# State-space scan layer followed by a multi-head latent-attention layer

A Trainium2 kernel in Tile, and a series of changes to it. Each change is traced through the code, then its result is given.

The kernel normalises 1060 columns of input in three column tiles, then runs a grouped causal convolution and state-space scan, writing gated results to DRAM scratch. `phase_out`, `phase_ple` and `phase_mla_in` project them and prepare the latent keys, queries and gates; `phase_sample` and `phase_prompt` then compute the attention for the 32 sampled tokens and the 1024 prompt tokens. The tensor engine forms products from high and low `F32R` halves into PSUM banks, the scalar engine evaluates `Exp`, `Ln` and `Square`, and the vector and gpsimd engines do the elementwise work. Buffers come from pools whose tags have fixed slot counts. Tile derives waits from tile accesses, and a new tile of a full tag waits until all accessors of an older one are done.

## The inputs

The reference program's inputs, by name, type and shape:

~~~text
x_prompt: float32 [1, 1024, 1024]
x_sample: float32 [1, 32, 1024]
cache_conv: float32 [1, 1, 3, 4096]
state_ssm: float32 [1, 1, 32, 64, 128]
cache_kv_latent: float32 [1, 1, 1024, 256]
cache_k_rope: float32 [1, 1, 1024, 32]
p_prompt: float32 [2, 1, 1024, 256]
p_sample: float32 [2, 1, 32, 256]
ln_w: float32 [2, 1024]
ssd_in_w: float32 [1, 1024, 6176]
ssd_conv_w: float32 [1, 4, 4096]
ssd_conv_b: float32 [1, 4096]
ssd_dt_bias: float32 [1, 32]
ssd_A_log: float32 [1, 32]
ssd_D: float32 [1, 32]
ssd_norm_w: float32 [1, 2048]
ssd_out_w: float32 [1, 2048, 1024]
mla_in_w: float32 [1, 1024, 1696]
mla_q_a_norm: float32 [1, 384]
mla_q_b_w: float32 [1, 384, 1536]
mla_kv_a_norm: float32 [1, 256]
mla_kv_b_w: float32 [1, 256, 2048]
mla_q_nope_norm: float32 [1, 64]
mla_q_rope_norm: float32 [1, 32]
mla_k_nope_norm: float32 [1, 64]
mla_k_rope_norm: float32 [1, 32]
mla_out_w: float32 [1, 1024, 1024]
ple_up_w: float32 [2, 256, 1024]
ple_norm_w: float32 [2, 1024]
ple_gate_w: float32 [2, 1024, 1024]
~~~

## The kernel

This version passes the check below. Parts that the changes do not touch are left out, as marked.

~~~python
import itertools
import math
from contextlib import ExitStack
import numpy as np
import concourse.bass as bass
import concourse.tile as tile
from concourse import mybir
F32 = mybir.dt.float32
F32R = mybir.dt.float32r
AF = mybir.ActivationFunctionType
ALU = mybir.AluOpType
AX = mybir.AxisListType
EPS = 1e-6
BIG = 2.0 ** 100
P = 128
T1 = 1060
RAWB = 6
TILES1 = [(0, 384), (384, 384), (768, 292)]
SMP1 = 1028
T = 1056
HB = [(0, 528), (528, 528)]
SCALE = 96.0 ** -0.5
def _pv_layout():
    off, table = 0, {}
    for name, n in (
        ("lnw0", 8), ("lnw1", 8), ("plen0", 8), ("plen1", 8), ("cw", 128), ("cb", 32),
        ("cache", 96), ("D", 16), ("snw", 16), ("qan", 3), ("kvan", 2), ("qn", 1), ("qr", 1),
        ("qrs", 1), ("kn", 1), ("krn", 1), ("krs", 1), ("dtb", 1), ("alog", 1),
    ):
        table[name] = (off, n)
        off += n
    return table, off
PV, NPV = _pv_layout()
def layout(inp):
    f = lambda a: np.ascontiguousarray(np.asarray(a), dtype=np.float32)
    g = {k: np.asarray(v) for k, v in inp.items()}
    A = {}
# ... lines 38 to 48 left out
    def put(name, a):
        o, n = PV[name]
        a = np.asarray(a)
        pv[: a.shape[0], o : o + n] = a.reshape(a.shape[0], n)
# ... lines 53 to 67 left out
    put("qn", np.tile(g["mla_q_nope_norm"][0], 2)[:, None])
    put("kn", np.tile(g["mla_k_nope_norm"][0], 2)[:, None])
    swap = lambda v: np.concatenate([v[16:], v[:16]])
    put("qr", np.tile(g["mla_q_rope_norm"][0], 4)[:, None])
    put("qrs", np.tile(swap(g["mla_q_rope_norm"][0]), 4)[:, None])
# ... lines 73 to 99 left out
    A["wq32"] = f(np.tile(wq[None], (32, 1)))
# ... lines 101 to 113 left out
    A["cosT"] = f(np.tile(cT, (4, 1)))
    A["sinT"] = f(np.tile(sT, (4, 1)))
# ... lines 116 to 129 left out
OUTS = {
# ... lines 131 to 138 left out
def bc_last(ap, n):
    return ap.unsqueeze(len(ap.shape)).to_broadcast(list(ap.shape) + [n])
def bc_mid(ap, n):
    return ap.unsqueeze(1).to_broadcast([ap.shape[0], n, ap.shape[1]])
def rsqrt(nc, c, out, ps, scale, eps):
    nc.scalar.activation(out, ps, AF.Ln, bias=eps, scale=scale)
    nc.scalar.activation(out, out, AF.Exp, scale=-0.5)
def sigmoid(nc, out, x):
    nc.scalar.activation(out, x, AF.Exp, scale=-1.0)
    nc.vector.tensor_scalar(out, out, 1e30, None, op0=ALU.min)
    nc.scalar.activation(out, out, AF.Ln, bias=1.0)
    nc.scalar.activation(out, out, AF.Exp, scale=-1.0)
def load_weight(c, src, nk, m, scale=None):
    nc = c.nc
    raw = c.wp.tile([P, nk, m], F32, tag="wraw", name="wraw")
    nc.sync.dma_start(raw, src)
    if scale is not None:
        ws = c.wp.tile([P, nk, m], F32, tag="wraw", name="wsc")
        nc.gpsimd.tensor_tensor(ws, raw, bc_last(scale, m), op=ALU.mult)
        raw = ws
    wh = c.wp.tile([P, nk, m], F32R, tag="wh", name="wh")
    wl = c.wp.tile([P, nk, m], F32R, tag="wl", name="wl")
    nc.scalar.activation(wh, raw, AF.Copy)
    nc.gpsimd.tensor_tensor(wl, raw, wh.bitcast(F32), op=ALU.subtract)
    return wh, wl
def gemm(c, ps, w, acts, sl, m=P, first=True, last=True):
    wh, wl = w
    n = len(acts)
    for k, (ah, al) in enumerate(acts):
        a, b = ah[:, sl], al[:, sl]
        for i, (ww, aa) in enumerate(((wh, a), (wh, b), (wl, a))):
            c.nc.tensor.matmul(ps, ww[:, k, :m], aa, start=first and k == 0 and i == 0, stop=last and k == n - 1 and i == 2)
def split(c, h, l, x, eng_h=None, eng_l=None):
    nc = c.nc
    (eng_h or (lambda o, i: nc.scalar.activation(o, i, AF.Copy)))(h, x)
    (eng_l or nc.vector).tensor_tensor(l, x, h.bitcast(F32), op=ALU.subtract)
def pvc(c, name, i=0, n=1, rows=P):
    o, _ = PV[name]
    return c.pv[:rows, o + i : o + i + n]
def phase_ssd(c, ctx):
    nc, tc, I, O = c.nc, c.tc, c.I, c.O
    es = ExitStack()
    hnp = es.enter_context(tc.tile_pool(name="hn", bufs=1))
    hn = []
    mm = es.enter_context(tc.tile_pool(name="ps_mm", bufs=3, space=bass.MemoryType.PSUM))
    pt = es.enter_context(tc.tile_pool(name="ps_tr", bufs=2, space=bass.MemoryType.PSUM))
    py = es.enter_context(tc.tile_pool(name="ps_y", bufs=1, space=bass.MemoryType.PSUM))
    pst = es.enter_context(tc.tile_pool(name="ps_st", bufs=1, space=bass.MemoryType.PSUM))
    pn = es.enter_context(tc.tile_pool(name="ps_n", bufs=1, space=bass.MemoryType.PSUM))
    for j in range(3):
        hh, hl = [], []
        for k in range(8):
            hh.append(hnp.tile([P, TILES1[j][1]], F32R, tag=f"hh{j}", name=f"hh{j}_{k}", bufs=8))
            hl.append(hnp.tile([P, TILES1[j][1]], F32R, tag=f"hl{j}", name=f"hl{j}_{k}", bufs=8))
        hn.append((hh, hl))
    with tc.tile_pool(name="xin", bufs=2) as xp:
        for j, (o, n) in enumerate(TILES1):
            xt = xp.tile([P, 8, n], F32, tag="xt", name=f"xt{j}")
            for q in range(4):
                nc.sync.dma_start(xt[:, 2 * q : 2 * q + 2, :], I["xT"][:, 2 * q : 2 * q + 2, o : o + n])
            sq = xp.tile([P, 8, n], F32, tag="sq", name=f"sq{j}", bufs=1)
            nc.scalar.activation(sq[:, 0:4], xt[:, 0:4], AF.Square)
            nc.scalar.activation(sq[:, 4:8], xt[:, 4:8], AF.Square)
            ss = xp.tile([P, n], F32, tag="ss", name=f"ss{j}")
            nc.vector.tensor_reduce(ss, sq.rearrange("p k n -> p n k"), axis=AX.X, op=ALU.add)
            ps = pn.tile([P, 512], F32, tag="n", name=f"psn{j}")
            nc.tensor.matmul(ps[:, :n], c.ones, ss, start=True, stop=True)
            r = xp.tile([P, n], F32, tag="r", name=f"r{j}")
            rsqrt(nc, c, r, ps[:, :n], 1.0 / 1024, c.eps)
            for k in range(8):
                hf = xp.tile([P, n], F32, tag="hf", name=f"hf{j}_{k}")
                nc.vector.scalar_tensor_tensor(hf, xt[:, k], pvc(c, "lnw0", k), r, op0=ALU.mult, op1=ALU.mult)
                hh, hl = hn[j][0][k], hn[j][1][k]
                nc.scalar.activation(hh, hf, AF.Copy)
                (nc.vector if k % 2 else nc.gpsimd).tensor_tensor(hl, hf, hh.bitcast(F32), op=ALU.subtract)
    def mblock(wsrc, m, evac):
        w = load_weight(c, wsrc, 8, m)
        for j, (o, n) in enumerate(TILES1):
            ps = mm.tile([P, 512], F32, tag="mm", name="mm")
            acts = list(zip(hn[j][0], hn[j][1]))
            gemm(c, ps[:m, :n], w, acts, slice(0, n), m)
            evac(j, o, n, ps[:m, :n])
    kp = es.enter_context(tc.tile_pool(name="keep", bufs=1))
    tokT = kp.tile([P, 9, 96], F32, name="tokT")
    cd_all = kp.tile([P, 32, 9], F32, name="cd_all")
    conv_c = kp.tile([P, 32, 2, 3], F32, name="conv_c")
    if c.ngroups < 8:
        nc.gpsimd.memset(conv_c, 0.0)
    acs_d = c.dp.tile([32, T1], F32, name="acs_d")
    ea_d = c.dp.tile([32, T1], F32, name="ea_d")
    cd_d = c.dp.tile([32, 9], F32, name="cd_d")
    with tc.tile_pool(name="dt", bufs=1) as dp:
        def t(name):
            return dp.tile([32, T1], F32, name=name, tag=name)
        xr = t("xr")
        mblock(I["dtW"], 32, lambda j, o, n, ps: nc.scalar.activation(
            xr[:, o : o + n], ps, AF.Identity, bias=pvc(c, "dtb", rows=32)))
        e, w, w2, pp = t("e"), t("w"), t("w2"), t("pp")
        nc.scalar.activation(e, xr, AF.Abs)
        nc.scalar.activation(e, e, AF.Exp, scale=-1.0)
        nc.vector.tensor_scalar(w, e, 2.0, None, op0=ALU.add)
        nc.vector.reciprocal(w, w)
        nc.vector.tensor_tensor(w, w, e, op=ALU.mult)
        nc.vector.tensor_tensor(w2, w, w, op=ALU.mult)
        nc.vector.tensor_scalar(pp, w2, 1.0 / 17, None, op0=ALU.mult)
        for d in (15, 13, 11, 9, 7, 5, 3):
            nc.vector.scalar_tensor_tensor(pp, pp, 1.0 / d, w2, op0=ALU.add, op1=ALU.mult)
        nc.vector.scalar_tensor_tensor(pp, pp, 1.0, w, op0=ALU.add, op1=ALU.mult)
        nc.vector.tensor_scalar(xr, xr, 0.0, None, op0=ALU.max)
        stk = dp.tile([96, T1], F32, name="stk", tag="stk")
        dtv = stk[0:32]
        nc.vector.scalar_tensor_tensor(dtv, pp, 2.0, xr, op0=ALU.mult, op1=ALU.add)
        aneg = dp.tile([32, 1], F32, name="aneg", tag="aneg")
        nc.scalar.activation(aneg, pvc(c, "alog", rows=32), AF.Exp)
        nc.vector.tensor_scalar(aneg, aneg, -1.0, None, op0=ALU.mult)
        nc.vector.tensor_scalar(w, dtv, aneg, None, op0=ALU.mult)
# ... lines 255 to 263 left out
        cdt = dp.tile([32, 9], F32, name="cdt", tag="cdt")
        nc.vector.tensor_copy(cdt[:, 0:8], e[:, 127:1024:128])
        nc.vector.tensor_copy(cdt[:, 8:9], e[:, T1 - 1 : T1])
        nc.gpsimd.dma_start(cd_d, cdt)
        nc.gpsimd.dma_start(cd_all, cd_d.partition_broadcast(P))
        nc.vector.tensor_copy(stk[32:64], acs)
        w3 = w2
        nc.vector.tensor_tensor(
            w3[:, 0:1024].rearrange("p (a b) -> p a b", b=128),
            bc_last(acs[:, 127:1024:128], 128),
            acs[:, 0:1024].rearrange("p (a b) -> p a b", b=128), op=ALU.subtract)
        nc.vector.tensor_tensor(w3[:, SMP1:], acs[:, T1 - 1 : T1].to_broadcast([32, 32]), acs[:, SMP1:], op=ALU.subtract)
        nc.vector.memset(w3[:, 1024:SMP1], 0.0)
        nc.scalar.activation(w3, w3, AF.Exp)
        nc.vector.tensor_tensor(stk[64:96], w3, dtv, op=ALU.mult)
        for ch in range(9):
            o, L = (ch * 128, 128) if ch < 8 else (SMP1, 32)
            ps = pn.tile([P, 512], F32, tag="n", name="pstk")
            nc.tensor.transpose(ps[:L, :96], stk[:, o : o + L], c.ident[:96, :96])
            nc.vector.tensor_copy(tokT[:L, ch], ps[:L, :96])
    wk = es.enter_context(tc.tile_pool(name="work", bufs=1))
    def raw_block(wsrc):
        raw = kp.tile([P, 3 + T1], F32, tag="raw", name="raw", bufs=RAWB)
        def ev(j, o, n, ps):
            nc.scalar.activation(raw[:, 3 + o : 3 + o + n], ps, AF.Copy)
        mblock(wsrc, P, ev)
        return raw
    def conv_block(wsrc, b):
        raw = raw_block(wsrc)
        nc.gpsimd.memset(raw[:, 0:3], 0.0)
        nc.gpsimd.tensor_copy(raw[:, SMP1 : SMP1 + 3], pvc(c, "cache", 3 * b, 3))
        nc.gpsimd.tensor_copy(conv_c[:, b, 0], raw[:, 1024:1027])
        nc.gpsimd.tensor_copy(conv_c[:, b, 1], raw[:, T1 : T1 + 3])
        xh = kp.tile([P, T1], F32, tag="cx", name="cx", bufs=6)
        nc.scalar.activation(xh, raw[:, 0:T1], AF.Identity, scale=pvc(c, "cw", 4 * b), bias=pvc(c, "cb", b))
        for k in (1, 2, 3):
            nc.vector.scalar_tensor_tensor(xh, raw[:, k : k + T1], pvc(c, "cw", 4 * b + k), xh, op0=ALU.mult, op1=ALU.add)
        th = raw[:, 0:T1]
        sigmoid(nc, th, xh)
        nc.vector.tensor_tensor(xh, th, xh, op=ALU.mult)
        return xh
    def gate(g, b, S):
        z = raw_block(I["inW"][6 * g + 4 + b])[:, 3:]
        th = kp.tile([P, 3 + T1], F32, tag="raw", name="zs", bufs=RAWB)[:, 3:]
        sigmoid(nc, th, z)
        nc.gpsimd.tensor_tensor(z, th, z, op=ALU.mult)
        for j, (o, n) in enumerate(TILES1):
            yb = S["y"][j][:, b, :n]
            nc.gpsimd.tensor_tensor(yb, yb, z[:, o : o + n], op=ALU.mult)
    def scan_group(g, S):
        hT = None
        ys = S["y"] = []
        for j in range(3):
            y = wk.tile([P, 2, 384], F32, tag="y", name=f"y{j}", bufs=6)
            ys.append(y)
        nc.gpsimd.memset(ys[2][:, :, 256:260], 0.0)
        for ch in range(9):
# ... lines 321 to 324 left out
            if ch == 8:
                nc.scalar.dma_start(O["ssm_o"][0][:, 256 * g : 256 * g + 256], hT)
                hT = wk.tile([P, 256], F32, tag="hT", name="hT0", bufs=3)
                nc.sync.dma_start(hT, I["h0T"][:, 256 * g : 256 * g + 256])
            ab = wk.tile([P, 4, 128], F32, tag="ab", name="ab", bufs=2)
            nc.sync.dma_start(ab[:L, :, :L], acs_d[4 * g : 4 * g + 4, cs].partition_broadcast(L))
            eb = wk.tile([P, 2, 128], F32, tag="eb", name="eb", bufs=2)
            for hf in range(2):
                nc.sync.dma_start(eb[64 * hf : 64 * hf + 64, :, :L], ea_d[4 * g + hf : 4 * g + 4 : 2, cs].partition_broadcast(64))
            tr = pt.tile([P, 512], F32, tag="tr", name="tr")
# ... lines 335 to 339 left out
            xd = wk.tile([P, 256], F32, tag="xd", name="xd", bufs=2)
            xe = wk.tile([P, 256], F32, tag="xe", name="xe", bufs=2)
            bt = wk.tile([P, 128], F32, tag="bt", name="bt", bufs=2)
            cbm = wk.tile([P, 128], F32, tag="cbm", name="cbm", bufs=2)
# ... lines 344 to 348 left out
            dm = wk.tile([P, 4, 128], F32, tag="dm", name="dm", bufs=2)
            for h in range(4):
                nc.vector.tensor_scalar(dm[:L, h, :L], ab[:L, h, :L], tokT[:L, ch, 32 + 4 * g + h : 33 + 4 * g + h], 0.0, op0=ALU.subtract, op1=ALU.min)
            ex = wk.tile([P, 4, 128], F32, tag="ex", name="ex", bufs=2)
            nc.scalar.activation(ex[:L, :, :L], dm[:L, :, :L], AF.Exp)
            nc.vector.tensor_tensor(ex[:L, :, :L], ex[:L, :, :L], bc_mid(cbm[:L, :L], 4), op=ALU.mult)
            yp = py.tile([P, 2, 2, 128], F32, tag="y", name="yp")
# ... lines 356 to 361 left out
            st = pst.tile([P, 512], F32, tag="st", name="st")
            nc.tensor.matmul(st[:, :256], bt[:L], xe[:L], start=True, stop=True)
            hN = wk.tile([P, 256], F32, tag="hT", name="hT", bufs=3)
            if hT is None:
                nc.vector.tensor_copy(hN, st[:, :256])
            else:
                hm = wk.tile([P, 256], F32, tag="hm", name="hm")
# ... lines 369 to 374 left out
            else:
                t1 = wk.tile([P, 2, 128], F32, tag="t1", name="t1")
# ... lines 377 to 385 left out
    def finish(g, S, j):
        o, n = TILES1[j]
        y = S["y"][j]
        sq = wk.tile([P, 2, 384], F32, tag="sq", name="ysq")
        nc.scalar.activation(sq[:, :, :n], y[:, :, :n], AF.Square)
        ss = wk.tile([P, 384], F32, tag="yss", name="yss")
        nc.gpsimd.tensor_tensor(ss[:, :n], sq[:, 0, :n], sq[:, 1, :n], op=ALU.add)
        ps = pn.tile([P, 512], F32, tag="n", name="psy")
        nc.tensor.matmul(ps[:, :n], c.ones, ss[:, :n], start=True, stop=True)
        r = wk.tile([P, 384], F32, tag="yr", name="yr")
        rsqrt(nc, c, r[:, :n], ps[:, :n], 1.0 / 256, c.eps)
        for b in range(2):
            yb = y[:, b, :n]
            nc.vector.scalar_tensor_tensor(yb, yb, pvc(c, "snw", 2 * g + b), r[:, :n], op0=ALU.mult, op1=ALU.mult)
            np_ = min(n, 1024 - o)
            nc.sync.dma_start(c.y_d[2 * g + b][:, o : o + np_], yb[:, :np_])
            if j == 2:
                nc.sync.dma_start(c.y_d[2 * g + b][:, 1024:], yb[:, 260:292])
    Ss = [{} for _ in range(9)]
    def bc_blocks(g):
        Ss[g]["B"] = conv_block(I["inW"][6 * g], 16 + g)
        Ss[g]["C"] = conv_block(I["inW"][6 * g + 1], 24 + g)
    def x_block(g, b):
        Ss[g].setdefault("x", []).append(conv_block(I["inW"][6 * g + 2 + b], 2 * g + b))
    G = c.ngroups
    bc_blocks(0)
    x_block(0, 0)
    x_block(0, 1)
    for g in range(G):
        scan_group(g, Ss[g])
        if g + 1 < G:
            bc_blocks(g + 1)
        if g:
            gate(g - 1, 0, Ss[g - 1])
            gate(g - 1, 1, Ss[g - 1])
        if g + 1 < G:
            x_block(g + 1, 0)
        else:
            gate(g, 0, Ss[g])
        if g:
            for j in range(3):
# ... lines 427 to 435 left out
def pair(ap, n=264):
    return ap.rearrange("p (a n) -> p a n", a=2)
def mm2(c, name):
    return c.ps.tile([P, 2, 512], F32, tag="mm2", name=name, bufs=3)
def gemm2(c, ps, w, acts, kofs=0, nk=None, m=P, first=True, last=True):
    for a in range(2):
        gemm(c, ps[:m, a, :264], w, acts, slice(264 * a, 264 * a + 264), m, first, last)
def sumsq(c, pool, x, acc, first, wt=None):
    nc = c.nc
    if first:
        nc.scalar.activation(acc, x, AF.Square)
    else:
        sq = wt("sq") if wt else pool.tile([P, 528], F32, tag="sq", name="sq", bufs=2)
        nc.scalar.activation(sq, x, AF.Square)
        nc.gpsimd.tensor_tensor(acc, acc, sq, op=ALU.add)
def norm_r(c, pool, acc, n, tag):
    nc = c.nc
    ps = c.ps.tile([P, 2, 512], F32, tag="n2", name="n2", bufs=1)
    for a in range(2):
        nc.tensor.matmul(ps[:, a, :264], c.ones, acc[:, 264 * a : 264 * a + 264], start=True, stop=True)
    r = pool.tile([P, 528], F32, tag=tag, name=tag, bufs=2)
    rsqrt(nc, c, pair(r), ps[:, :, :264], 1.0 / n, c.eps)
    return r
def phase_out(c, src_d, W, nkb, res, hpool, tmp, ypool, half_done):
    nc = c.nc
    hs, rs = [], []
    for hf, (o, n) in enumerate(HB):
        acts = []
        for k in range(nkb):
            raw = ypool.tile([P, 528], F32, tag="yraw", name="yraw", bufs=3)
            nc.sync.dma_start(raw, src_d[k][:, o : o + n])
            yh = ypool.tile([P, 528], F32R, tag="yh", name="yh", bufs=c.ybufs)
            yl = ypool.tile([P, 528], F32R, tag="yl", name="yl", bufs=c.ybufs)
            split(c, yh, yl, raw)
            acts.append((yh, yl))
        row = []
        acc = tmp.tile([P, 528], F32, tag="acc", name="acc", bufs=2)
        for m in range(8):
            ps = mm2(c, "pso")
            for u in range(nkb // 8):
                w = load_weight(c, W[m][:, 8 * u : 8 * u + 8], 8, P)
                gemm2(c, ps, w, acts[8 * u : 8 * u + 8], first=u == 0, last=u == nkb // 8 - 1)
            xr = ypool.tile([P, 528], F32, tag="xres", name="xres", bufs=2)
            nc.sync.dma_start(xr, res[m][:, o : o + n])
            h = ypool.tile([P, 528], F32, tag="hf", name="hf", bufs=2)
            nc.vector.tensor_tensor(pair(h), ps[:, :, :264], pair(xr), op=ALU.add)
            hh = hpool.tile([P, 528], F32R, tag="hH", name="hH", bufs=16)
            hl = hpool.tile([P, 528], F32R, tag="hL", name="hL", bufs=16)
            split(c, hh, hl, h)
            sumsq(c, tmp, h, acc, m == 0)
            row.append((hh, hl))
        hs.append(row)
        rs.append(norm_r(c, tmp, acc, 1024, "r"))
    return hs, rs
def phase_ple(c, i, hs, rs, tmp, ppool, emit):
    nc, I = c.nc, c.I
    pact = []
    for hf, (o, n) in enumerate(HB):
        row = []
        for k in range(2):
            raw = ppool.tile([P, 528], F32, tag="praw", name="praw", bufs=1)
            nc.sync.dma_start(raw, I[f"pT{i}"][:, k, o : o + n])
            ph = ppool.tile([P, 528], F32R, tag="pH", name="pH", bufs=4)
            pl = ppool.tile([P, 528], F32R, tag="pL", name="pL", bufs=4)
# ... lines 500 to 502 left out
    for m in range(8):
        wu = load_weight(c, I[f"upW{i}"][m], 2, P)
        wg = load_weight(c, I[f"gateW{i}"][m], 8, P, scale=pvc(c, f"plen{i}", 0, 8))
        for hf in range(2):
            pu = mm2(c, "pu")
            gemm2(c, pu, wu, pact[hf])
            u = ppool.tile([P, 528], F32, tag="u", name="u", bufs=3)
# ... lines 510 to 512 left out
            t1 = ppool.tile([P, 528], F32, tag="t1", name="t1", bufs=2)
# ... lines 514 to 516 left out
            hr = ppool.tile([P, 528], F32, tag="hr", name="hr", bufs=1)
# ... lines 518 to 521 left out
def phase_mla_in(c, h1s, r1, tmp, st):
    nc, tc, I, O = c.nc, c.tc, c.I, c.O
    def wt(name):
        return tmp.tile([P, 528], F32, tag="w", name=name, bufs=12)
    def mblock(wsrc, m, evac):
        w = load_weight(c, wsrc, 8, m, scale=pvc(c, "lnw1", 0, 8))
        for hf in range(2):
            ps = mm2(c, "psi")
            gemm2(c, ps, w, h1s[hf], m=m)
            evac(hf, ps[:m, :, :264])
    def latent(nblk, wofs, n, wname, done):
        raws = [[None] * nblk for _ in range(2)]
        accs = [None, None]
        for b in range(nblk):
            def ev(hf, ps, b=b):
                raw = wt("lraw")
                nc.vector.tensor_tensor(pair(raw), ps, pair(r1[hf]), op=ALU.mult)
                if b == 0:
                    accs[hf] = tmp.tile([P, 528], F32, tag="acc", name="acc", bufs=2)
                sumsq(c, tmp, raw, accs[hf], b == 0, wt)
                raws[hf][b] = raw
# ... lines 543 to 549 left out
    def split_to(pairs, cols, x, xs):
        h, l = pairs
        hv, lv = h[:, cols], l[:, cols]
        nc.scalar.activation(hv, x[:, xs], AF.Copy)
        nc.vector.tensor_tensor(lv, x[:, xs], hv.bitcast(F32), op=ALU.subtract)
    def kv_done(b, hf, x):
        o = 528 * hf
        nc.sync.dma_start(O["lat_o"][b, :, o : o + 528], x)
        n = 528 if hf == 0 else 496
        split_to(st.latp[b], slice(o, o + n), x, slice(0, n))
        if hf == 1:
            split_to(st.lats[b], slice(1024, 1056), x, slice(496, 528))
            nc.gpsimd.tensor_copy(st.latn[:, b], x[:, 496:528])
    latent(2, 0, 256, "kvan", kv_done)
    def ev_kr(hf, ps):
# ... lines 565 to 571 left out
        pn = c.ps.tile([P, 2, 512], F32, tag="n2", name="n2", bufs=1)
# ... lines 573 to 578 left out
        nc.vector.scalar_tensor_tensor(sink, kswp, pvc(c, "krs", rows=32), sink, op0=ALU.mult, op1=ALU.mult)
        nc.vector.tensor_tensor(cosk, cosk, sink, op=ALU.add)
        nc.vector.tensor_tensor(cosk, cosk, krr, op=ALU.mult)
        nc.sync.dma_start(O["kr_o"][:, cs], cosk)
        nc.sync.dma_start(c.kr_d[0][:, cs], cosk)
    mblock(I["krW"], 32, ev_kr)
    def qa_done(b, hf, x):
        split_to(st.qan[b], slice(528 * hf, 528 * hf + 528), x, slice(0, 528))
        if hf == 1:
            nc.gpsimd.tensor_copy(st.qanf[:, b], x[:, 496:528])
    latent(3, 2, 384, "qan", qa_done)
    for b in range(8):
        def ev(hf, ps, b=b):
            gh = wt("gh")
            nc.vector.tensor_tensor(pair(gh), ps, pair(r1[hf]), op=ALU.mult)
            th = wt("gt")
            sigmoid(nc, th, gh)
            nc.vector.tensor_tensor(gh, th, gh, op=ALU.mult)
            nc.sync.dma_start(c.sg_d[b][:, 528 * hf : 528 * hf + 528], gh)
        mblock(I["miW"][5 + b], P, ev)
def head_sq(c, ps, n, pool=None):
    sq = (pool or c.pre).tile([P, 352 if pool else 512], F32, tag="hsq", name="hsq", bufs=2)
    c.nc.scalar.activation(sq[:, :n], ps, AF.Square)
    return sq
def head_norm(c, ps, sq, w, n, bd, x=None):
    nc = c.nc
    pn = c.ps.tile([P, 512], F32, tag="mm", name="hn", bufs=2)
    nc.tensor.matmul(pn[:, :n], bd[0], sq[:, :n], start=True, stop=True)
    r = c.pre.tile([P, 512], F32, tag="hr_", name="hr_", bufs=2)
    rsqrt(nc, c, r[:, :n], pn[:, :n], 1.0 / bd[1], c.eps)
    if x is None:
        x = c.pre.tile([P, 512], F32, tag="hx", name="hx", bufs=4)
    nc.vector.scalar_tensor_tensor(x[:, :n], ps, w, r[:, :n], op0=ALU.mult, op1=ALU.mult)
    return x
def parts(par):
    return slice(64 * par, 64 * par + 64)
def rope_rows(par, i=0):
    o = 32 * i + (64 if par == 0 else 0)
    return slice(o, o + 32)
def gap_rows(par, i=0):
    return rope_rows(par, 1 - i)
KEYB = 4
def phase_sample(c, st, ahead):
    nc, tc, I, O = c.nc, c.tc, c.I, c.O
    es = ExitStack()
    sp = es.enter_context(tc.tile_pool(name="smp", bufs=1, reuse_waits="tile"))
    NA = 352
    def bank(name, tag="mm"):
        return c.ps.tile([P, 512], F32, tag=tag, name=name, bufs=2)
    units, kt = [], {}
    def key_gemm(p, a):
        if a == 0:
            kt[p] = (
                sp.tile([P, T], F32R, tag="kh", name=f"skh{p}", bufs=KEYB),
                sp.tile([P, T], F32R, tag="kl", name=f"skl{p}", bufs=KEYB),
                load_weight(c, I["kW"][p], 2, P),
            )
        ps = bank("psk", "s1")
        gemm(c, ps[:, :NA], kt[p][2], st.lats, slice(NA * a, NA * a + NA))
        units.append((p, a, ps, head_sq(c, ps[:, :NA], NA, sp)))
    def key_norm():
        p, a, ps, sq = units.pop(0)
        cols = slice(NA * a, NA * a + NA)
        x = sp.tile([P, NA], F32, tag="hx", name="hx", bufs=2)
        head_norm(c, ps[:, :NA], sq, pvc(c, "kn"), NA, (c.bd64, 64), x=x)
        h, l = kt[p][0], kt[p][1]
        nc.scalar.activation(h[:, cols], x, AF.Copy)
        nc.vector.tensor_tensor(l[:, cols], x, h[:, cols].bitcast(F32), op=ALU.subtract)
    todo = [(p, a) for p in range(8) for a in range(3)]
    def unit():
        if todo:
            key_gemm(*todo.pop(0))
        if len(units) > 1 or (units and not todo):
            key_norm()
    krn = sp.tile([96, T], F32, tag="t3", name="krs_")
    krs = sp.tile([96, T], F32R, name="krst")
# ... lines 655 to 657 left out
    latt = sp.tile([P, 9, 256], F32, name="latt")
    nc.sync.dma_start(latt[:, 0:8], I["latt"])
    unit()
    unit()
    nc.scalar.activation(krs, krn, AF.Copy)
    nc.vector.tensor_tensor(krs[64:96], krn[64:96], krs[64:96].bitcast(F32), op=ALU.subtract)
    qs = sp.tile([32, 16, 96], F32, tag="t1", name="qs")
    qsf = qs.rearrange("p h d -> p (h d)")
    for v in range(6):
        w = sp.tile([P, 3, 256], F32, tag="qw", name="qw", bufs=2)
# ... lines 668 to 674 left out
    sq = sp.tile([32, 16, 96], F32, tag="t2", name="sqq")
    nc.scalar.activation(sq, qs, AF.Square)
    rr = sp.tile([32, 2, 16], F32, name="rr")
# ... lines 678 to 681 left out
    wq = sp.tile([32, 96], F32, name="wq")
    nc.sync.dma_start(wq, I["wq32"])
    cs = sp.tile([32, 64], F32, name="cs")
# ... lines 685 to 687 left out
    t = sp.tile([32, 16, 32], F32, name="qt")
# ... lines 689 to 691 left out
    q3 = sp.tile([32, 16, 3, 32], F32, tag="t2", name="q3")
    for i in range(3):
        nc.vector.tensor_tensor(q3[:, :, i], qs[:, :, 64:96], t, op=ALU.add)
    qn = sp.tile([32, 16, 64], F32, tag="t3", name="qn")
# ... lines 696 to 699 left out
    qrt = sp.tile([96, 512], F32R, name="qrt")
# ... lines 701 to 705 left out
    qnt = [[sp.tile([P, 4, 64 * b + 64], F32R, name=f"qnt{b}{i}") for i in range(2)] for b in range(2)]
# ... lines 707 to 724 left out
    def scores(g):
        pss = [c.ps.tile([P, 512], F32, tag=t, name="pss", bufs=2)[:, :NA] for t in ("o", "o", "st")]
        mx = sp.tile([P, 12], F32, tag="mx", name="mx", bufs=2)
        pp = sp.tile([P, 3, NA], F32, tag="t2", name="pp")
# ... lines 729 to 745 left out
    def output(g, pp, mx):
        ppf = pp.rearrange("p a n -> p (a n)")
        pt = sp.tile([P, 9, 128], F32, tag="t1", name="pt")
        wv = sp.tile([P, 2, 256], F32, tag="wv", name="wv", bufs=2)
        nc.sync.dma_start(wv, I["vW"][g])
        sg = sp.tile([P, 2, 32], F32, tag="sgs", name="sgs", bufs=2)
        for b in range(2):
            nc.sync.dma_start(sg[:, b], c.sg_d[2 * g + b][:, 1024:1056])
        for q0, nt in ((0, 4), (4, 4), (8, 1)):
            L = 128 if nt == 4 else 32
# ... lines 756 to 764 left out
        for t in range(9):
            L = 128 if t < 8 else 32
            nc.tensor.matmul(po[:, :256], pt[:L, t], latt[:L, t], start=t == 0, stop=t == 8)
        un = sp.tile([P, 256], F32, tag="un", name="un")
# ... lines 769 to 773 left out
        ut = sp.tile([P, 256], F32, tag="ut", name="ut")
# ... lines 775 to 781 left out
        os_ = sp.tile([P, 2, 32], F32, tag="os", name="os", bufs=2)
# ... lines 783 to 800 left out
ST_PIECES = [
# ... lines 802 to 804 left out
H_ACT = (1, 4, 7, 10)
L_ENG = ("vector", "gpsimd")
V32 = (0, 3, 7)
class Prompt:
    def __init__(self, c, st):
        self.c, self.st, self.x = c, st, {}
    def rope_block(self, g):
        c, nc, I = self.c, self.c.nc, self.c.I
        w = load_weight(c, I["qrW"][g], 3, P)
        fq = c.pre.tile([P, 1024], F32, tag="ropf", name="ropf")
        sw = c.pre.tile([P, 1024], F32, tag="rops", name="rops")
        for a in range(2):
            cols = slice(512 * a, 512 * a + 512)
            ps = c.ps.tile([P, 512], F32, tag="mm", name="psr", bufs=2)
# ... lines 819 to 825 left out
        for a in range(2):
            cols = slice(512 * a, 512 * a + 512)
            wc = c.pre.tile([P, 512], F32, tag="wcos", name="wcos")
            ws = c.pre.tile([P, 512], F32, tag="wsin", name="wsin")
# ... lines 830 to 838 left out
    def prep(self, p):
        c, I = self.c, self.c.I
        self.x[p] = out = []
        for wsrc, nk, acts, wn in ((I["qnW"][p], 3, self.st.qan, "qn"), (I["kW"][p], 2, self.st.latp, "kn")):
            w = load_weight(c, wsrc, nk, P)
            for a in range(2):
                ps = c.ps.tile([P, 512], F32, tag="mm", name="psqk", bufs=2)
                gemm(c, ps, w, acts, slice(512 * a, 512 * a + 512))
                out.append(head_norm(c, ps, head_sq(c, ps, 512), pvc(c, wn), 512, (c.bd64, 64)))
                yield
def run(*gens):
    for g in gens:
        for _ in g:
            pass
def phase_prompt(c, st, pr):
    nc, tc, I, O = c.nc, c.tc, c.I, c.O
    es = ExitStack()
    ap_ = es.enter_context(tc.tile_pool(name="att", bufs=1, reuse_waits="tile"))
    krt = ap_.tile([P, 1024], F32, tag="op", name="krt")
# ... lines 858 to 860 left out
    def operands(i):
        qk = {}
        for nm in ("qh", "ql", "kh", "kl"):
            qk[nm] = [ap_.tile([P, 1024], F32R, name=f"{nm}{i}{par}") for par in range(2)]
# ... lines 865 to 890 left out
    def values(g):
        out = []
        wv = load_weight(c, I["vW"][g], 2, 256)
        for t in range(8):
            ps = c.ps.tile([P, 512], F32, tag="mm", name="psv", bufs=2)
# ... lines 896 to 901 left out
            if t in V32:
                vf = ap_.tile([P, 2, 3, 64], F32, tag="vf", name="vf", bufs=len(V32))
# ... lines 904 to 907 left out
            vh = ap_.tile([P, 2, 3, 64], F32R, tag="vh", name="vh", bufs=8 - len(V32))
            vl = ap_.tile([P, 2, 3, 64], F32R, tag="vl", name="vl", bufs=8 - len(V32))
            nc.gpsimd.memset(vh[:, :, 1].bitcast(F32), 1.0)
            nc.gpsimd.memset(vl[:, :, 1].bitcast(F32), 0.0)
            vd = vh[:, :, 0::2]
            nc.scalar.activation(vd, pv_, AF.Copy)
            nc.vector.tensor_tensor(vl[:, :, 0::2], pv_, vd.bitcast(F32), op=ALU.subtract)
            out.append((vh, vl))
        return out
    def row_max(i, par):
        qk = bufs[i]
        qh, ql, kh, kl = (qk[n][par] for n in ("qh", "ql", "kh", "kl"))
        mrow = gap_rows(par, i).start + 10
        mx = ap_.tile([P, 16], F32, tag="mx", name="mx", bufs=2)
        for b in range(8):
            n = max(256, 128 * (b + 1))
            ng, w = (1, n) if n <= 512 else (2, n // 2)
            for a in range(ng):
                ps = c.ps.tile([P, 512], F32, tag="s1", name="s1", bufs=2)
                nc.tensor.matmul(ps[:, :w], qh[:, 128 * b : 128 * b + 128], kh[:, a * w : a * w + w], start=True, stop=True)
                col = b if b < 4 else 2 * b + a
                nc.vector.tensor_reduce(mx[:, col : col + 1], ps[:, : (w if b else 128)], axis=AX.X, op=ALU.max)
        nc.vector.tensor_reduce(mx[:, 4:8], mx[:, 8:16].rearrange("p (a b) -> p a b", b=2), axis=AX.X, op=ALU.max)
        pm = c.ps.tile([P, 512], F32, tag="s1", name="pm", bufs=2)
        nc.tensor.transpose(pm[:8, :128], mx[:, 0:8], c.ident)
        mr = ap_.tile([8, 128], F32R, tag="mr", name="mr", bufs=2)
        nc.scalar.activation(mr, pm[:8, :128], AF.Copy, scale=-1.0)
        nc.gpsimd.dma_start(ql[mrow : mrow + 1, :], mr)
    def head(vt, i, par, opair):
        qk = bufs[i]
        qh, ql, kh, kl = (qk[n][par] for n in ("qh", "ql", "kh", "kl"))
        po = [c.ps.tile([P, 512], F32, tag="o", name="o", bufs=2) for _ in range(2)]
        for idx, (j, q0, n) in enumerate(ST_PIECES):
            ps = c.ps.tile([P, 512], F32, tag="st", name="st", bufs=2)
            ks = slice(128 * j, 128 * j + 128)
            q = slice(q0, q0 + n)
            for t, (a_, b_) in enumerate(((kh, qh), (kh, ql), (kl, qh))):
                nc.tensor.matmul(ps[:, :n], a_[:, ks], b_[:, q], start=t == 0, stop=t == 2)
            pf = ap_.tile([P, 512], F32, tag="pf", name="pf", bufs=3)
            if j not in V32:
                ph = ap_.tile([P, 512], F32R, tag="ph", name="ph", bufs=3)
                pl = ap_.tile([P, 512], F32R, tag="pl", name="pl", bufs=2)
# ... lines 950 to 970 left out
        for a in range(2):
            rec = ap_.tile([P, 512], F32, tag="rec", name="rec")
# ... lines 973 to 982 left out
    for p in range(8):
# ... lines 984 to 991 left out
        opair = ap_.tile([P, 1024], F32, tag="op", name="op")
        sg = ap_.tile([P, 1024], F32, tag="sg", name="sg")
# ... lines 994 to 1005 left out
def build(tc, nc, I, O, dbg=None, ngroups=8, upto=9):
# ... lines 1007 to 1010 left out
    with ctx:
        cp = ctx.enter_context(tc.tile_pool(name="const", bufs=1))
        c.wp = ctx.enter_context(tc.tile_pool(name="wts", bufs=2))
        c.dp = ctx.enter_context(tc.tile_pool(name="dscr", bufs=1, space=bass.MemoryType.DRAM))
        def scratch(name, shape):
            return [c.dp.tile(shape[1:], F32, name=f"{name}{i}") for i in range(shape[0])]
# ... lines 1017 to 1021 left out
        c.pv = cp.tile([P, NPV], F32, name="pv")
        nc.sync.dma_start(c.pv, I["pv"])
        cst = cp.tile([P, 3, P], F32, name="cst")
        nc.sync.dma_start(cst, I["cst"])
        c.ident, c.ones, c.tri = cst[:, 0], cst[:, 1], cst[:, 2]
        bd = cp.tile([P, 2, P], F32, name="bd")
        nc.sync.dma_start(bd, I["bd"])
        c.bd64, c.bd32 = bd[:, 0], bd[:, 1]
        c.eps = cp.tile([P, 1], F32, name="eps")
# ... lines 1031 to 1033 left out
        if upto < 2:
            return
        opened = []
        def stop():
            for e in reversed(opened):
                e.close()
        def pool(name, side="left", **kw):
            e = ExitStack()
            opened.append(e)
            return e.enter_context(tc.tile_pool(name=name, bufs=1, side=side, reuse_waits="tile", **kw)), e
        c.ps, ps_es = pool("psA", space=bass.MemoryType.PSUM)
        hp, hp_es = pool("hp", "right")
        tmp, tmp_es = pool("tmpA")
        yp, yp_es = pool("yp")
        c.ybufs = 16
        hs, rs = phase_out(c, c.y_d, I["outW"], 16, I["xres"], hp, tmp, yp, None)
        yp_es.close()
        h1p, h1_es = pool("h1p")
        pp, pp_es = pool("pp")
        h1s = [[None] * 8 for _ in range(2)]
        accs = [None, None]
        def emit0(m, hf, h1):
            nc.sync.dma_start(c.h1_d[m][:, 528 * hf : 528 * hf + 528], h1)
            hh = h1p.tile([P, 528], F32R, tag="hH", name="h1H", bufs=16)
            hl = h1p.tile([P, 528], F32R, tag="hL", name="h1L", bufs=16)
            split(c, hh, hl, h1)
            h1s[hf][m] = (hh, hl)
            if m == 0:
                accs[hf] = tmp.tile([P, 528], F32, tag="acc", name="acc1", bufs=2)
            sumsq(c, tmp, h1, accs[hf], m == 0)
        phase_ple(c, 0, hs, rs, tmp, pp, emit0)
        if upto < 3:
            return stop()
        pp_es.close()
        hp_es.close()
        mp, mp_es = pool("mp", "right")
        st = Ctx()
        st.qan = [(mp.tile([P, T], F32R, name=f"qanH{k}"), mp.tile([P, T], F32R, name=f"qanL{k}")) for k in range(3)]
        st.latp = [(mp.tile([P, 1024], F32R, name=f"lpH{k}"), mp.tile([P, 1024], F32R, name=f"lpL{k}")) for k in range(2)]
        sp_, sp_es = pool("lats", "right")
        st.lats = [(sp_.tile([P, T], F32R, name=f"lsH{k}"), sp_.tile([P, T], F32R, name=f"lsL{k}")) for k in range(2)]
        st.latn = sp_.tile([P, 2, 32], F32, name="latn")
        st.qanf = sp_.tile([P, 3, 32], F32, name="qanf")
        mt, mt_es = pool("mt", "right")
        r1 = [norm_r(c, mt, accs[hf], 1024, "r1") for hf in range(2)]
        for k in range(2):
            for a in range(2):
                raw = mt.tile([P, 528], F32, tag="w", name="lc", bufs=12)[:, :512]
# ... lines 1082 to 1088 left out
        ps_es.close()
        c.ps, ps_es = pool("psB", space=bass.MemoryType.PSUM)
        c.pre, pre_es = pool("pre")
        pr = Prompt(c, st)
        phase_sample(c, st, itertools.chain(pr.prep(0), pr.rope_block(0)))
# ... lines 1094 to 1098 left out
        if upto < 4:
            return stop()
        c.ps, ps_es = pool("psD", space=bass.MemoryType.PSUM)
        hp, hp_es = pool("hp2", "right")
        tmp, tmp_es = pool("tmpD")
        yp, yp_es = pool("op")
        c.ybufs = 16
        hs, rs = phase_out(c, c.o_d, I["oW"], 8, c.h1_d, hp, tmp, yp, None)
        yp_es.close()
        pp, pp_es = pool("pp2")
        phase_ple(c, 1, hs, rs, tmp, pp, lambda m, hf, h1: nc.sync.dma_start(
            O["y_o"][m, :, 528 * hf : 528 * hf + 528], h1))
        pp_es.close()
# ... lines 1112 to 1114 left out
def kernel(**inputs):
    import concourse.bacc as _bacc
    from concourse.bass_utils import run_bass_kernel_spmd as _run
    nc = _bacc.Bacc("TRN2", target_bir_lowering=False, num_devices=1)
    arrays = {f"in_{k}": v for k, v in layout(inputs).items()}
    I = {k[3:]: nc.dram_tensor(k, v.shape, mybir.dt.from_np(v.dtype), kind="ExternalInput").ap() for k, v in arrays.items()}
    O = {k: nc.dram_tensor(f"out_{k}", s, F32, kind="ExternalOutput").ap() for k, s in OUTS.items()}
    with tile.TileContext(nc, schedule_with_timeline_sim=True) as tc:
        build(tc, nc, I, O)
    r = _run(nc, [arrays], core_ids=[0]).results[0]
# ... lines 1125 to 1136 left out
~~~

## The check

Each version is built for the chip and then run in the instruction-level simulator with its race detector on. The run must end, and the outputs must be finite and agree with the reference within bounds. A version can fail by a data race (a PSUM bank conflict among them), a semaphore race, a deadlock, NaN or inf, wrong values, a read of memory that it has not written, or a refusal by the build. The simulator fills memory that was never written with NaN and refuses most reads of bytes that still belong to an earlier tile. Tile gives a tile its slot at its first write; tiles of one tag take their slots in the order in which the code first writes them, while other ready work may be reordered; a deadlock over slots is found when the kernel is built.

## Change 1, to the kernel above

~~~diff
--- before.py
+++ after.py
@@ -196,13 +196,14 @@
             xt = xp.tile([P, 8, n], F32, tag="xt", name=f"xt{j}")
             for q in range(4):
                 nc.sync.dma_start(xt[:, 2 * q : 2 * q + 2, :], I["xT"][:, 2 * q : 2 * q + 2, o : o + n])
-            sq = xp.tile([P, 8, n], F32, tag="sq", name=f"sq{j}", bufs=1)
-            nc.scalar.activation(sq[:, 0:4], xt[:, 0:4], AF.Square)
-            nc.scalar.activation(sq[:, 4:8], xt[:, 4:8], AF.Square)
-            ss = xp.tile([P, n], F32, tag="ss", name=f"ss{j}")
-            nc.vector.tensor_reduce(ss, sq.rearrange("p k n -> p n k"), axis=AX.X, op=ALU.add)
             ps = pn.tile([P, 512], F32, tag="n", name=f"psn{j}")
-            nc.tensor.matmul(ps[:, :n], c.ones, ss, start=True, stop=True)
+            for k in range(8):
+                sq = xp.tile([P, n], F32, tag="sq", name=f"sq{j}_{k}", bufs=4)
+                if k % 3 == 2:
+                    nc.gpsimd.tensor_tensor(sq, xt[:, k], xt[:, k], op=ALU.mult)
+                else:
+                    nc.scalar.activation(sq, xt[:, k], AF.Square)
+                nc.tensor.matmul(ps[:, :n], c.ones, sq, start=k == 0, stop=k == 7)
             r = xp.tile([P, n], F32, tag="r", name=f"r{j}")
             rsqrt(nc, c, r, ps[:, :n], 1.0 / 1024, c.eps)
             for k in range(8):
~~~

The change replaces the one-shot square, `tensor_reduce` and single matmul of the first norm with eight per-block squares, shared between the scalar and gpsimd engines, that eight matmuls sum in `ps`. Two things are to be checked: whether the eight matmuls into `ps` form one accumulation group started only at `k == 0`, and whether each of the four `sq` slots is rewritten only after its matmul has read it.

`ps` is `[P, 512]` F32, 2048 bytes, one bank, from `pn` with `bufs=1`. The five PSUM pools of `phase_ssd` hold 3 + 2 + 1 + 1 + 1 = 8 banks, so no other live tile shares it. All eight matmuls write `ps[:, :n]` and are ordered as writers of one tile. The Trainium skill's page "PSUM — Partial Sum Buffer" says that a starting matmul clears the written-bits of its bank and overwrites, and later ones add where the bits are set. `start=k == 0` does the first once and k = 1 to 7 add, so `Ln` reads a sum over 8 × 128 = 1024 rows, matching `1.0 / 1024`.

Each column tile writes eight `sq` tiles into four slots: k = 2 and 5 on gpsimd, the other six on scalar. Tile k + 4 takes its slot once the matmul that read the older tile is done. That matmul needs only its own `sq`, `c.ones` and `ps`, and `ps` is freed by the previous column tile's `Ln`. No wait points forward. The slots take 4 × 1536 = 6144 bytes, where one `sq` took 12,288.

Verdict: it passes the check.

Result: the version passed the check.

## Change 2, to the kernel above

~~~diff
--- before.py
+++ after.py
@@ -633,9 +633,9 @@
                 sp.tile([P, T], F32R, tag="kl", name=f"skl{p}", bufs=KEYB),
                 load_weight(c, I["kW"][p], 2, P),
             )
-        ps = bank("psk", "s1")
+        ps = bank("psk")
         gemm(c, ps[:, :NA], kt[p][2], st.lats, slice(NA * a, NA * a + NA))
-        units.append((p, a, ps, head_sq(c, ps[:, :NA], NA, sp)))
+        units.append((p, a, ps, head_sq(c, ps[:, :NA], NA)))
     def key_norm():
         p, a, ps, sq = units.pop(0)
         cols = slice(NA * a, NA * a + NA)
@@ -928,7 +928,7 @@
                 col = b if b < 4 else 2 * b + a
                 nc.vector.tensor_reduce(mx[:, col : col + 1], ps[:, : (w if b else 128)], axis=AX.X, op=ALU.max)
         nc.vector.tensor_reduce(mx[:, 4:8], mx[:, 8:16].rearrange("p (a b) -> p a b", b=2), axis=AX.X, op=ALU.max)
-        pm = c.ps.tile([P, 512], F32, tag="s1", name="pm", bufs=2)
+        pm = c.ps.tile([P, 512], F32, tag="mm", name="pm", bufs=2)
         nc.tensor.transpose(pm[:8, :128], mx[:, 0:8], c.ident)
         mr = ap_.tile([8, 128], F32R, tag="mr", name="mr", bufs=2)
         nc.scalar.activation(mr, pm[:8, :128], AF.Copy, scale=-1.0)
~~~

The change moves `psk` and `pm` from tag "s1" to tag "mm" and takes the squares of `key_gemm` from `c.pre` instead of `sp`. Two things are to be checked: whether `head_norm` can get a "mm" slot for `hn` while `units` holds `psk` tiles, and whether the two `hsq` slots in `c.pre` serve both `units` and `Prompt.prep` without a circular wait.

Tag "mm" of `psB` has two slots. While `todo` lasts, `unit()` calls `key_gemm` first and `key_norm` only when `units` holds two entries. The two adjacent `unit()` calls therefore first write "mm" in this order: `psk` for (0, 0), `psk` for (0, 1), then `hn`. The Square in `head_sq` is not the last reader of a `psk`; the `scalar_tensor_tensor` of `head_norm` is.

So `hn` is the third tile for two slots. The slot of (0, 0) is freed by that `scalar_tensor_tensor`, which needs `r`, whose `Ln` reads `hn`. The slot of (0, 1) is freed only by the next `key_norm`, whose own `hn` is also on "mm" and is first written later. Both slots wait on `hn`, and `hn` waits on a slot.

The two `hsq` slots are filled by the same two Squares and are freed when the matmul into `pn` reads them. `prep` consumes its own `sq` in `head_norm` before `yield`, so `hsq` alone closes no circle. With `hn` stuck, neither slot is freed. `pm` lies later, in `phase_prompt`.

Verdict: it deadlocks.

Result: the version deadlocked.

~~~text
DeadlockException: Deadlock detected!
Tile wh_14146 (needed by I-14148, InstActivation from kernel.py::161) is waiting for a slot of tag 'wh' (without tag= or offset=, a tile's tag is its name) of pool 'wts' (bufs=2); all of that tag's slots are held by wh_14051, wh_14112.
Tile wcos_15092 (needed by I-15094, InstDMACopy from kernel.py::830) is waiting for a slot of tag 'wcos' (without tag= or offset=, a tile's tag is its name) of pool 'pre' (bufs=1); all of that tag's slots are held by wcos_15085.
Tile wsin_15093 (needed by I-15095, InstDMACopy from kernel.py::831) is waiting for a slot of tag 'wsin' (without tag= or offset=, a tile's tag is its name) of pool 'pre' (bufs=1); all of that tag's slots are held by wsin_15086.
[cut]
~~~

## Change 3, on top of change 1

~~~diff
--- before.py
+++ after.py
@@ -191,7 +191,8 @@
             hh.append(hnp.tile([P, TILES1[j][1]], F32R, tag=f"hh{j}", name=f"hh{j}_{k}", bufs=8))
             hl.append(hnp.tile([P, TILES1[j][1]], F32R, tag=f"hl{j}", name=f"hl{j}_{k}", bufs=8))
         hn.append((hh, hl))
-    with tc.tile_pool(name="xin", bufs=2) as xp:
+    kp = es.enter_context(tc.tile_pool(name="keep", bufs=1))
+    with tc.tile_pool(name="xin", bufs=2, side="right") as xp:
         for j, (o, n) in enumerate(TILES1):
             xt = xp.tile([P, 8, n], F32, tag="xt", name=f"xt{j}")
             for q in range(4):
@@ -207,19 +208,25 @@
             r = xp.tile([P, n], F32, tag="r", name=f"r{j}")
             rsqrt(nc, c, r, ps[:, :n], 1.0 / 1024, c.eps)
             for k in range(8):
-                hf = xp.tile([P, n], F32, tag="hf", name=f"hf{j}_{k}")
+                hf = xp.tile([P, n], F32, tag="hf", name=f"hf{j}_{k}", bufs=3)
                 nc.vector.scalar_tensor_tensor(hf, xt[:, k], pvc(c, "lnw0", k), r, op0=ALU.mult, op1=ALU.mult)
                 hh, hl = hn[j][0][k], hn[j][1][k]
                 nc.scalar.activation(hh, hf, AF.Copy)
-                (nc.vector if k % 2 else nc.gpsimd).tensor_tensor(hl, hf, hh.bitcast(F32), op=ALU.subtract)
-    def mblock(wsrc, m, evac):
-        w = load_weight(c, wsrc, 8, m)
+                (nc.vector if k % 3 == 1 else nc.gpsimd).tensor_tensor(hl, hf, hh.bitcast(F32), op=ALU.subtract)
+    def mblock(*blocks):
+        ws = [load_weight(c, wsrc, 8, m) for wsrc, m, _ in blocks]
         for j, (o, n) in enumerate(TILES1):
-            ps = mm.tile([P, 512], F32, tag="mm", name="mm")
-            acts = list(zip(hn[j][0], hn[j][1]))
-            gemm(c, ps[:m, :n], w, acts, slice(0, n), m)
-            evac(j, o, n, ps[:m, :n])
-    kp = es.enter_context(tc.tile_pool(name="keep", bufs=1))
+            for w, (_, m, evac) in zip(ws, blocks):
+                ps = mm.tile([P, 512], F32, tag="mm", name="mm")
+                acts = list(zip(hn[j][0], hn[j][1]))
+                gemm(c, ps[:m, :n], w, acts, slice(0, n), m)
+                evac(j, o, n, ps[:m, :n])
+    def raw_block(wsrc, *with_):
+        raw = kp.tile([P, 3 + T1], F32, tag="raw", name="raw", bufs=RAWB)
+        def ev(j, o, n, ps):
+            nc.scalar.activation(raw[:, 3 + o : 3 + o + n], ps, AF.Copy)
+        mblock(*with_, (wsrc, P, ev))
+        return raw
     tokT = kp.tile([P, 9, 96], F32, name="tokT")
     cd_all = kp.tile([P, 32, 9], F32, name="cd_all")
     conv_c = kp.tile([P, 32, 2, 3], F32, name="conv_c")
@@ -232,8 +239,8 @@
         def t(name):
             return dp.tile([32, T1], F32, name=name, tag=name)
         xr = t("xr")
-        mblock(I["dtW"], 32, lambda j, o, n, ps: nc.scalar.activation(
-            xr[:, o : o + n], ps, AF.Identity, bias=pvc(c, "dtb", rows=32)))
+        first = raw_block(I["inW"][0], (I["dtW"], 32, lambda j, o, n, ps: nc.scalar.activation(
+            xr[:, o : o + n], ps, AF.Identity, bias=pvc(c, "dtb", rows=32))))
         e, w, w2, pp = t("e"), t("w"), t("w2"), t("pp")
         nc.scalar.activation(e, xr, AF.Abs)
         nc.scalar.activation(e, e, AF.Exp, scale=-1.0)
@@ -283,14 +290,8 @@
             nc.tensor.transpose(ps[:L, :96], stk[:, o : o + L], c.ident[:96, :96])
             nc.vector.tensor_copy(tokT[:L, ch], ps[:L, :96])
     wk = es.enter_context(tc.tile_pool(name="work", bufs=1))
-    def raw_block(wsrc):
-        raw = kp.tile([P, 3 + T1], F32, tag="raw", name="raw", bufs=RAWB)
-        def ev(j, o, n, ps):
-            nc.scalar.activation(raw[:, 3 + o : 3 + o + n], ps, AF.Copy)
-        mblock(wsrc, P, ev)
-        return raw
-    def conv_block(wsrc, b):
-        raw = raw_block(wsrc)
+    def conv_block(wsrc, b, raw=None):
+        raw = raw or raw_block(wsrc)
         nc.gpsimd.memset(raw[:, 0:3], 0.0)
         nc.gpsimd.tensor_copy(raw[:, SMP1 : SMP1 + 3], pvc(c, "cache", 3 * b, 3))
         nc.gpsimd.tensor_copy(conv_c[:, b, 0], raw[:, 1024:1027])
@@ -404,7 +405,7 @@
                 nc.sync.dma_start(c.y_d[2 * g + b][:, 1024:], yb[:, 260:292])
     Ss = [{} for _ in range(9)]
     def bc_blocks(g):
-        Ss[g]["B"] = conv_block(I["inW"][6 * g], 16 + g)
+        Ss[g]["B"] = conv_block(I["inW"][6 * g], 16 + g, None if g else first)
         Ss[g]["C"] = conv_block(I["inW"][6 * g + 1], 24 + g)
     def x_block(g, b):
         Ss[g].setdefault("x", []).append(conv_block(I["inW"][6 * g + 2 + b], 2 * g + b))
@@ -463,7 +464,7 @@
     for hf, (o, n) in enumerate(HB):
         acts = []
         for k in range(nkb):
-            raw = ypool.tile([P, 528], F32, tag="yraw", name="yraw", bufs=3)
+            raw = ypool.tile([P, 528], F32, tag="yraw", name="yraw", bufs=5)
             nc.sync.dma_start(raw, src_d[k][:, o : o + n])
             yh = ypool.tile([P, 528], F32R, tag="yh", name="yh", bufs=c.ybufs)
             yl = ypool.tile([P, 528], F32R, tag="yl", name="yl", bufs=c.ybufs)
@@ -1046,7 +1047,7 @@
         hp, hp_es = pool("hp", "right")
         tmp, tmp_es = pool("tmpA")
         yp, yp_es = pool("yp")
-        c.ybufs = 16
+        c.ybufs = 18
         hs, rs = phase_out(c, c.y_d, I["outW"], 16, I["xres"], hp, tmp, yp, None)
         yp_es.close()
         h1p, h1_es = pool("h1p")
@@ -1103,7 +1104,7 @@
         hp, hp_es = pool("hp2", "right")
         tmp, tmp_es = pool("tmpD")
         yp, yp_es = pool("op")
-        c.ybufs = 16
+        c.ybufs = 18
         hs, rs = phase_out(c, c.o_d, I["oW"], 8, c.h1_d, hp, tmp, yp, None)
         yp_es.close()
         pp, pp_es = pool("pp2")
~~~

The change lets `mblock` run several weight blocks per column tile, computes the first `raw` block beside `dtW`, opens `keep` before a right-side `xin`, and enlarges several buffer counts. Two things are to be checked: whether the two weights held through the `mblock` loop fit the two slots of "wraw", "wh" and "wl", and whether `hn`, `keep` and `xin` fit in SBUF together.

`load_weight` without `scale` writes one "wraw", one "wh" and one "wl" tile, and `c.wp` has `bufs=2`. Only the call that makes `first` passes two blocks, `dtW` and then `I["inW"][0]`, so it fills each tag exactly. The loop over `j` needs nothing further from `wts`: its gemms read `hn`, take one of three "mm" banks, and scalar evacuates into `xr` or `raw`. After j = 2 both pairs are free for the next load. `first` is one of six "raw" slots, and `conv_block` uses it for g = 0.

Per partition, `hn` takes 16 × 1060 × 4 = 67,840 bytes. `keep` takes 6 × 4252 + 6 × 4240 + 5376 = 56,328. `xin` takes 24,576 + 6144 + 3072 + 4608 = 38,400. With 24,576 for `wts` and 3896 for the printed constants the sum is 191,040. The Trainium skill's page "SBUF — State Buffer" gives about 208 KiB usable, 212,992 bytes. In `phase_out`, `yp` takes 45 × 2112 = 95,040; with `hp` 67,584, `tmpA` 12,672 and the same 28,472 that is 203,768.

Verdict: it passes the check.

Result: the version passed the check.
